# A change to a kernel

A Trainium2 kernel in raw Bass. Each change is traced through the code before it is run; then its result is given, and at the end why.

## The inputs

From the reference program:

~~~python
D_MODEL = 2048
BATCH = 1
SEQ = 256
DEPTH = 1
HEAD_DIM = 128
NSA_HEADS = 8
NSA_KV_HEADS = 2
CMP_LEN = 32
CMP_STRIDE = 16
CMP_HIDDEN = 2 * HEAD_DIM
SEL_BLOCK = 64
SEL_TOP_N = 16
NSA_WINDOW = 512
NSA_Q_CHUNK = 64
SWA_HEADS = 8
SWA_KV_HEADS = 2
SWA_WINDOW = 128
MOBA_HEADS = 8
MOBA_KV_HEADS = 2
MOBA_BLOCK = 256
MOBA_TOP_K = 3
MOBA_Q_CHUNK = 16
BAND_BLOCK = 128
N_BUCKETS = 32
BUCKET_MAX_DIST = 128
TOTAL_HEADS = NSA_HEADS + SWA_HEADS + MOBA_HEADS
N_BRANCHES = 3
MIX_WIDTH = NSA_HEADS * HEAD_DIM
D_FF = 4 * D_MODEL
RMS_EPS = 1e-6
NEG_INF = -1e30
FORCE_SCORE = 1e30
TINY = 1e-30
SPLIT_POINTS = tuple(int(v) for v in np.cumsum(SPLIT_SIZES)[:-1])
D_IN = sum(SPLIT_SIZES)
DEPTH_2 = 2
CHUNK = 64
Q_BLOCK = 128
NORM_EPS = 1e-6
A_HEADS = 8
A_HEAD_DIM = 128
IDX_HEADS = 16
IDX_DIM = 64
TOPK_MAX = 256
POOL_WINDOWS = (2, 4, 8, 16)
POOL_GROUP = 256
POOL_WIDTH = POOL_GROUP * len(POOL_WINDOWS)
C_HEADS = 8
Q_LORA = 512
KV_LORA = 256
QK_NOPE = 128
QK_ROPE = 64
def setup_inputs(seed=0):
    out = dict(first_inputs(seed))
    for name, value in second_inputs(seed + 1).items():
        if name != "x":
            out[name + "_2"] = value
    return out
def setup_inputs(seed=0):
    import zlib
    import numpy as np
    out = dict(_drawn_inputs(seed))
    spreads = {}
    factors = {'swa_sinks': 4.01,
     'norm_mix': 3.519,
     'q_norm_g_2': 8.0,
     'kv_norm_g_2': 4.335,
     'lru_ba_2': 200.0,
     'lru_bx_2': 153.408,
     'lru_conv_b_2': 64.0,
     'lru_wa_2': 35.768,
     'lru_lambda_2': 26.432,
     'lru_conv_w_2': 8.0,
     'lru_wx_2': 8.0}
    for name, (base, spread) in spreads.items():
        noise = np.random.default_rng([zlib.crc32(name.encode()), seed]).standard_normal(out[name].shape)
        drawn = base * np.exp(spread * noise) if base else spread * noise
        out[name] = jnp.asarray(drawn.astype(out[name].dtype))
    for name, factor in factors.items():
        out[name] = (out[name] * factor).astype(out[name].dtype)
    return out
~~~

## The kernel

This version passes the check below. Parts that the changes do not touch are left out, as marked.

~~~python
from contextlib import ExitStack
import numpy as np
import concourse.bass as bass
from concourse import mybir
F32 = mybir.dt.float32
F32R = mybir.dt.float32r
I32 = mybir.dt.int32
ALU = mybir.AluOpType
ACT = mybir.ActivationFunctionType
AX = mybir.AxisListType.X
P = 128
TOK = 256
D = 2048
# ... lines 14 to 19 left out
SPLIT = 4
# ... lines 21 to 23 left out
BW = 512
NCH = 8
BIAS_ROWS = 32
BIAS_IN = 16 * 2 * (P // BIAS_ROWS)
HEADS, KV = 8, 2
HD = 128
# ... lines 30 to 85 left out
def build_program(nc, d):
    with ExitStack() as ctx:
        def sb(name, shape, dt=F32):
            return ctx.enter_context(nc.sbuf_tensor(name, shape, dt))
        def sem(name):
            return ctx.enter_context(nc.semaphore(name))
        xres = sb("xres", [P, 2, D])
# ... lines 93 to 97 left out
        lh = (l_both[:, :, 0:TOK], l_both[:, :, TOK:2 * TOK])
# ... lines 99 to 104 left out
        ident = sb("ident_sb", [P, P])
# ... lines 106 to 112 left out
        main = sb("main", [P, 11136])
        ps = ctx.enter_context(nc.psum_tensor("ps", [P, 8, 512], F32))
        scr = nc.dram_tensor("bias_rows", [24, BIAS_ROWS, 384], F32, kind="Internal").ap()
        def view(tensor, off, *dims):
            n = int(np.prod(dims))
            v = tensor[:, off:off + n]
            if len(dims) == 2:
                v = v.rearrange("p (a b) -> p a b", a=dims[0])
            if len(dims) == 3:
                v = v.rearrange("p (a b c) -> p a b c", a=dims[0], b=dims[1])
            return v
        raw_in = [sem(f"raw_in{i}") for i in range(RING)]
        hi_done, lo_done, chunk_used = sem("hi_done"), sem("lo_done"), sem("chunk_used")
        acc_free = sem("acc_free")
        rows_ready = sem("rows_ready")
        tp_done, thi_done, lhs_ready = sem("tp_done"), sem("thi_done"), sem("lhs_ready")
        cleared = sem("cleared")
        thi_half, lhs_half = sem("thi_half"), sem("lhs_half")
# ... lines 131 to 136 stand in the diff
        cmp_sum = sem("cmp_sum")
        merged = sem("merged")
        dve_seq, squares_done, pool_seq = sem("dve_seq"), sem("squares_done"), sem("pool_seq")
        stat_v, stat_a = sem("stat_v"), sem("stat_a")
        tt_done, half_out, x_rows, xt_pe, xt_hi, xt_lo, norm_v = [sem(n) for n in (
            "tt_done", "half_out", "x_rows", "xt_pe", "xt_hi", "xt_lo", "norm_v")]
        post_v, post_a, next_v, next_a = [sem(n) for n in ("post_v", "post_a", "next_v", "next_a")]
        at_t, at_qk, at_s, at_l, at_mx, at_e, at_r, at_p = [sem("at_" + n) for n in ("t", "qk", "s", "l", "mx", "e", "r", "p")]
        at_pt, at_ptc, at_pv, at_pvg, at_ohi, at_o = [sem("at_" + n) for n in ("pt", "ptc", "pv", "pvg", "ohi", "o")]
        out_st = sem("out_st")
        pool_pe, pool_dve, pool_act, lru_pe, conv_ready = [sem(n) for n in ("pool_pe", "pool_dve", "pool_act", "lru_pe", "conv_ready")]
        sp_v, sp_a = sem("sp_v"), sem("sp_a")
        ix_rows, ix_t, ix_q, ix_s, ix_r, ix_d = [sem("ix_" + n) for n in ("rows", "t", "q", "s", "r", "d")]
        conv_a, conv_m, hid_hi, hid_ready = [sem(n) for n in ("conv_a", "conv_m", "hid_hi", "hid_ready")]
        aux_in, lru_v, lru_a, rope_v, rope_a = [sem(n) for n in ("aux_in", "lru_v", "lru_a", "rope_v", "rope_a")]
        mlp_a, mlp_hi, mlp_lo = sem("mlp_a"), sem("mlp_hi"), sem("mlp_lo")
        rb_v, rb_pe, rb_a, z_a, z_v, conv_z, conv_d = [sem(n) for n in ("rb_v", "rb_pe", "rb_a", "z_a", "z_v", "conv_z", "conv_d")]
        row0_pe, row0_free = [sem(n) for n in ("row0_pe", "row0_free")]
# ... lines 155 to 166 left out
        tp4 = ps[:, 4:6, :].rearrange("p a (b c) -> p (a b) c", b=2)
# ... lines 168 to 195 left out
        gwide = late[:, 0:D]
# ... lines 197 to 217 left out
        def load_block(sp, q, w, row0, col, width=BW, nch=NCH, k0=0, kt=2):
            for c in range(nch):
                rows = w[row0 + P * kt * c:row0 + P * kt * (c + 1), :]
# ... lines 221 to 224 left out
        def split_hi(act, q, ks):
            for k in ks:
# ... lines 227 to 232 left out
                nc.scalar.activation(w_hi[:, k % RING, 0:n], raw[:, k % RING, 0:n], ACT.Copy).then_inc(hi_done, 1)
# ... lines 234 to 258 left out
        def mm_half(pe, q, k, lhs, kts, out, tt, first, last, w=BW):
# ... lines 260 to 331 left out
        def turn(pe, t, rows, ready, n=4, tp=None):
# ... lines 333 to 366 left out
        def gains(name, layer=0):
            a = PACK[name] + 16 * layer
            return pk[:, a:a + 16]
# ... lines 370 to 398 left out
        def bank(T, kind, n):
# ... lines 400 to 402 left out
        def pe_attend(pe, us, n0, e0, g0, T, between=None):
# ... lines 404 to 450 left out
        def act_attend(act, us, n0, e0, g0, T, between=None):
            ends = [j for j, u in enumerate(us) if u.last]
            for i in range(len(us) + out_lag(T)):
# ... lines 454 to 476 left out
                if 0 <= j < len(us) and us[j].last:
                    u, g = us[j], g0 + ends.index(j)
                    act.wait_ge(at_pv, n0 + j + 1)
                    nc.scalar.activation(u.out[0], ps[:, bank(T, "bo", g), 0:TOK], ACT.Copy).then_inc(at_ohi, 1)
        def dve_attend(dve, us, n0, g0, T, chain, between=None, ahead=None):
            ends = [j for j, u in enumerate(us) if u.last]
            for i in range(len(us) + out_lag(T)):
# ... lines 484 to 519 left out
                if 0 <= j < len(us):
# ... lines 521 to 525 left out
                    nc.vector.tensor_copy(T["pt"][n % 2][0:kk, 0:w], ps[0:kk, bank(T, "bp", n), 0:w]).then_inc(at_ptc, 1)
# ... lines 527 to 544 left out
        parts_d = [view(main, a, 2, BW) for a in (3072, 8272, 9296)]
        PAD = 16
        pu, pa, pb = [view(late, 1088 * j, 4, PAD + TOK) for j in range(3)]
        pu1, pb1 = [view(m_rows[:, j], 0, 4, PAD + TOK) for j in range(2)]
        pool_out = ps[:, 6:8, :].rearrange("p a (b c) -> p (a b) c", b=2)
        inv_head = view(late, 3264, 4, PAD)
        score = late[:, 2944:3328]
        relu_h = [late[:, 3328 + 384 * j:3712 + 384 * j] for j in range(2)]
        sel_mask, lim = main[:, 4176:4560], main[:, 4560:4944]
        ki2, kiT = view(main, 10400, 2, P), main[:, 10656:10912]
        wi_s, top1, top0 = main[:, 10912:10944], main[:, 10944:10952], main[:, 10952:10960]
        macc = view(main, 0, 2, D)
        hid2 = view(main, 4096, 2, BW)
        z4 = view(main, 4096, 4, TOK)
        tp_first = ps[:, 2:4, :].rearrange("p a (b c) -> p (a b) c", b=2)
# ... lines 560 to 565 stand in the diff
        junk = [late[:, 2944 + BW * j:2944 + BW * (j + 1)] for j in range(2)]
        zc = view(main, 0, 2, CD_X)
        zx, zy = view(main, 1664, 2, 1024), view(main, 0, 2, BW)
        rr, ii = view(main, 1664, 8, TOK), view(main, 3712, 8, TOK)
        xin, xc = view(main, 5760, 8, 3 + TOK), view(main, 7832, 8, TOK)
        mul = view(main, 5760, 8, TOK)
        decay_a, gy = view(late, 0, 8, TOK), (view(late, 2048, 4, TOK), view(main, 3712, 4, TOK))
        zq, zkv = m_rows[:, :, 0:1536], l_rows[:, :, 1536:3584]
        parts_m = [macc[:, :, BW * b:BW * (b + 1)] for b in (1, 2, 3)]
        qrow, kr2, krT = m_rows[:, :, 3584:4096].rearrange("p t (h c) -> p t h c", h=8), view(cst, 0, 2, P), main[:, 10112:10368]
        krT = (krT, cst[:, 2 * P:4 * P])
        qrT = view(late, 3072, 4, TOK)
# ... lines 578 to 593 left out
        O2, O4, O6 = 2, 4, 6
        Q_AB, Q_ABO, Q_F0, Q_CD, Q_CDO, Q_F1 = 68, 79, 83, 107, 114, 118
        U_AB, U_ABO, U_F0, U_CD, U_CDO, U_F1 = 72, 83, 90, 114, 127, 134
# ... lines 597 to 600 left out
        ud = [Unit([zab[:, tt, HD * h:HD * (h + 1)] for tt in range(2)], [zab[:, tt, 1024 + HD * h:1024 + HD * (h + 1)] for tt in range(2)],
# ... lines 602 to 604 left out
        um = [Unit([zq[:, tt, 192 * h:192 * h + HD] for tt in range(2)], [zkv[:, tt, 256 * h:256 * h + HD] for tt in range(2)],
                   [zkv[:, tt, 256 * h + HD:256 * h + 2 * HD] for tt in range(2)], cmask2, (mh[0][:, h, :], mh[1][:, h, :]),
                   TD["qk"][h % 2][:, 0:TOK], TD["qk"][h % 2][:, TOK:2 * TOK], scale=SM_MLA,
                   rope=(qrT[:, h // 2, :], krT[h % 2]))
              for h in range(HEADS)]
        HALVES = [t + b for t in (0, T_O, T_X1) for b in range(4)] + [T_CD]
# ... lines 611 to 616 stand in the diff
        AB_BLOCKS += [(BW * j, BW) for j in range(6)]
        AB_POOL = 5
        CD_BLOCKS = ((0, 512), (512, 320), (832, 512), (1344, 512), (1856, 512), (2368, 512))
        CD_W, CD_QU, CD_Y1, CD_KU, CD_END = [O2 + n for n in (40, 42, 48, 56, 60)]
# ... lines 621 to 624 left out
        for b, plan in ((2, BOTH), (3, BOTH), (4, LAST)):
            s0 = sum(n is None for n, _ in A_ORDER)
# ... lines 627 to 636 left out
        AMID_A, AMID_B, AMID_C = (4, 1, 32), (36, 1, 48), (4, 2, 28)
        OUT_ORDER = [(b, 1) for b in (1, 2, 3)] + [(0, 1), (0, 0)] + [(b, 0) for b in (1, 2, 3)]
        OUT_PARTS, OUT_ENDS = 12, (20, 24, 28, 32)
        AMID_OUT = (0, 1, OUT_PARTS)
        R_M, R_AB, R_CD = 6, 11, 14
# ... lines 642 to 647 left out
        def _(sp):
# ... lines 649 to 655 left out
            sp.dma_start(ident[:], d["ident"]).then_inc(ident_in, 16)
            sp.dma_start(xres[:, :, 0:2 * P], x_cols(0, 2 * P)).then_inc(x_half, 16)
            sp.dma_start(pk[:, a:n], d["pack"][:, a:n]).then_inc(head_in, 16)
            sp.dma_start(raw[:, 0, 0:w], wi[0:P, c:c + w]).then_inc(w_first, 16)
            sp.dma_start(raw[:, 0, w:2 * w], wi[P:2 * P, c:c + w]).then_inc(raw_in[0], 16)
            sp.dma_start(xres[:, :, 2 * P:BW], x_cols(2 * P, BW)).then_inc(x_in[0], 16)
            sp.dma_start(raw[:, 1, 0:w], wi[2 * P:3 * P, c:c + w]).then_inc(w_second, 16)
            sp.dma_start(raw[:, 1, w:2 * w], wi[3 * P:4 * P, c:c + w]).then_inc(raw_in[1], 16)
            sp.dma_start(xres[:, :, BW:BW + 2 * P], x_cols(BW, BW + 2 * P)).then_inc(x_third, 16)
            load_block(sp, 0, wi, 4 * P, c, width=w, nch=1, k0=2)
            sp.dma_start(xres[:, :, BW + 2 * P:2 * BW], x_cols(BW + 2 * P, 2 * BW)).then_inc(x_in[1], 16)
# ... lines 667 to 672 left out
            for k in range(NCH, len(A_ORDER)):
                b, c = A_ORDER[k]
                if b is None:
                    rows = d["cmp_w1"][c // NCH][4 * P * (c % NCH):4 * P * (c % NCH + 1), :]
# ... lines 677 to 736 left out
            for tt in range(2):
                for h in range(2):
                    sp.wait_ge(x_rows, 24 + 4 * tt + 2 * h + 2)
                    sp.dma_start(d["out"][P * tt:P * (tt + 1), 2 * BW * h:2 * BW * (h + 1)],
                                 xres[:, tt, 2 * BW * h:2 * BW * (h + 1)]).then_inc(out_st, 16)
            sp.wait_ge(out_st, 64)
        @block.gpsimd
        def _(pool):
# ... lines 745 to 754 left out
            pool.dma_start(sinkb, d["swa_sinks"].to_broadcast([P, HEADS])).then_inc(small_in, 16)
# ... lines 756 to 759 left out
            pool.dma_start(scr, r_rows.unsqueeze(1).to_broadcast([24, BIAS_ROWS, 384])).then_inc(scr_st, 16)
# ... lines 761 to 776 left out
            pool.sem_inc(merged, 1)
            with pool.Fori(0, 2) as i:
                for e in range(2):
                    pool.wait_ge(acc_free, U_M + 8 + 2 * e + 2 + 4 * i)
                    o = main[:, bass.ds(2 * BW * e + 4 * BW * i, 2 * BW)].rearrange("p (t c) -> p t c", t=2)
                    nc.gpsimd.tensor_tensor(o, o, ybuf, ALU.add).then_inc(merged, 1)
            for n in range(4):
                pool.wait_ge(acc_free, U_M + 16 + 2 * n + 2)
                o = mix[n]
                nc.gpsimd.tensor_tensor(o, o, ybuf, ALU.add).then_inc(merged, 1)
            pool.wait_ge(chunk_used, 8 * Q_O)
            pool.dma_start(gwide, d["norm_final"].to_broadcast([P, D])).then_inc(gain_in, 16)
            pool.wait_ge(gain_in, 16)
            for b in range(4):
                pool.wait_ge(squares_done, 16 + 4 * b + 2)
# ... lines 792 to 800 stand in the diff
                    nc.gpsimd.tensor_tensor(o, o, g, ALU.mult).then_inc(merged, 1)
            def load_mixer_end(layer):
                pool.wait_ge(at_o, G_L if layer == 0 else G_ALL)
                pool.wait_ge(at_pv, N_L if layer == 0 else N_ALL)
                pool.dma_start(gpost_mix, d["mix_post"][layer:layer + 1, :].to_broadcast([P, D])).then_inc(gain_in, 16)
                pool.dma_start(fcw.rearrange("p a b -> p (a b)"), d["ffn_conv_w"][layer]).then_inc(gain_in, 16)
                pool.dma_start(fcb, d["ffn_conv_b"][layer]).then_inc(gain_in, 16)
            def load_ffn_gains(layer):
                pool.wait_ge(acc_free, (U_F0, U_F1)[layer])
                pool.dma_start(gpost_ffn, d["ffn_post"][layer:layer + 1, :].to_broadcast([P, D])).then_inc(gain_in, 16)
            pool.wait_ge(merged, 13)
# ... lines 812 to 814 left out
            pool.dma_start(inv_head.rearrange("p a b -> p (a b)"), d["inv_head"].to_broadcast([P, 64])).then_inc(aux_in, 16)
            pool.wait_ge(pool_dve, 2)
# ... lines 817 to 856 stand in the diff
            first_products(0, (0,), lh[1], w_hi)
# ... lines 858 to 865 stand in the diff
            turn_part(4, (x_third, 16)).then_inc(tp_half, 1)
            pe.wait_ge(thi_done, 1)
            pe.wait_ge(hi_first, 2)
            first_products(1, (0,), lh[0], w_hi)
            pe.wait_ge(lhs_ready, 1)
# ... lines 871 to 873 left out
            turn_part(6, (x_in[1], 16)).then_inc(tp_done, 1)
# ... lines 875 to 877 left out
            pe.wait_ge(lo_done, 2)
            first_products(1, (1,), lh[0], w_lo).then_inc(chunk_used, 1)
# ... lines 880 to 886 stand in the diff
            for c in range(3, NCH):
                if c % 2 == 0:
                    pe.wait_ge(lhs_half, c // 2 + 1)
                else:
                    pe.wait_ge(lhs_ready, c // 2 + 1)
# ... lines 892 to 909 left out
            def cmp_chunk(n, k):
                s, c = n // NCH, n % NCH
                if n == 0:
                    pe.wait_ge(lhs_ready, T_CMP + 1)
# ... lines 914 to 965 left out
            def merge_chunks(c0, c1):
                for c in range(c0, c1):
                    n, k = c // 12, c % 12
                    j = k if k < 8 else k - 8
                    rows, kts = lh if k < 8 else mh, (2 * j, 2 * j + 1)
# ... lines 971 to 1008 left out
            def mlp_group(q, u, r, first=False, last=False):
                for b in range(4):
                    hook = None
                    if first and b == 0:
                        def hook(c):
                            if c == 1:
                                turn(pe, T_O + 3, xres[:, :, 3 * BW:4 * BW], (acc_free, U_O + 4))
                    turned_block(pe, q + b, u + b, range(4) if b % 2 == 0 else range(4, 8), hook=hook,
                                 need=(lhs_ready, T_O) if first and b == 0 else None)
                for b in range(4):
                    hook = None
                    if last and b > 0:
                        def hook(b=b):
                            turn(pe, T_X1 + b - 1, xres[:, :, BW * (b - 1):BW * b], (merged, 9 + b))
# ... lines 1023 to 1029 stand in the diff
                pe.wait_ge(pool_dve, 1 + b)
                pe.wait_ge(raw_in[b], 16 * (Q_AB + AB_POOL + 1))
                pw = raw[:, b, :].rearrange("p (k c) -> p k c", k=4)
                for j in range(4):
                    o = (pool_out, tp4)[b][:, j, :]
# ... lines 1035 to 1041 left out
            def index_step(p):
                if p == 0:
                    pe.wait_ge(ix_rows, 1)
                    pe.wait_ge(pool_dve, 6)
                    pe.wait_ge(lhs_ready, T_PU + 2)
# ... lines 1047 to 1098 left out
            def mixer_out(q, o, u, r, us, n, e, g):
                pe_attend(pe, us, n, e, g, TD, lambda i: out_chunks(q, o, u, r, amid(AMID_OUT, i - 1), amid(AMID_OUT, i)))
                pe.wait_ge(at_qk, e + HEADS)
                out_chunks(q, o, u, r, OUT_PARTS, OUT_ENDS[0] - 4)
                pe.wait_ge(at_l, n + HEADS)
                pe.wait_ge(at_ptc, n + HEADS)
                pe.wait_ge(at_o, g + HEADS)
                out_chunks(q, o, u, r, OUT_ENDS[0] - 4, OUT_ENDS[2])
                pe.wait_ge(acc_free, u + 5)
# ... lines 1108 to 1143 left out
            def ffn(s, q, o, u, t, h, layer):
# ... lines 1145 to 1152 left out
                for g in range(2):
# ... lines 1154 to 1156 left out
                    if g == 0:
                        first_block(s, q, o, acc(0))
                        turned_block(pe, q + 1, u + 1, range(4, 8), k0=o, hook=first_turn)
                        pe.wait_ge(lhs_ready, t + 1)
# ... lines 1161 to 1219 left out
            pe.wait_ge(lhs_ready, T_CD + 2)
# ... lines 1221 to 1235 left out
            pe.wait_ge(lhs_ready, T_CD + 7)
# ... lines 1237 to 1242 left out
        def _(act):
# ... lines 1244 to 1255 left out
            def squares_m(b):
                for tt in range(2):
                    square(macc[:, tt, BW * b:BW * (b + 1)], ssp[:, tt, b:b + 1])
# ... lines 1259 to 1261 left out
            def scaled(b, u, used, dst, scale, par, w=BW, func=ACT.Copy, row0=None):
                act.wait_ge(*((chunk_used, used) if row0 is None else (row0_pe, row0)))
                for tt in range(2):
                    if tt == 1 and row0 is not None:
                        act.wait_ge(chunk_used, used)
                    i = nc.scalar.activation(dst(tt), acc(par, w)[:, tt, :], func, scale=scale[:, tt:tt + 1])
                    if tt == 0 and row0 is not None:
                        i.then_inc(row0_free, 1)
# ... lines 1270 to 1299 stand in the diff
                split_hi(act, 0, range(2 * j + 2, min(8, 2 * j + 4)))
            act.wait_ge(pack_in, 16)
            for j in range(4):
                split_hi(act, 0, (8 + j,))
                squares(xres[:, :, BW * j:BW * (j + 1)], j, ssp)
# ... lines 1305 to 1315 left out
            i.then_inc(thi_done, 1)
# ... lines 1317 to 1328 left out
            nc.scalar.activation(hgr.rearrange("p (s h) -> p s h", s=2), ps[0:60, 4:6, 0:256], ACT.Copy).then_inc(cmp_gelu, 1)
# ... lines 1330 to 1340 left out
            def bc_amid(plan, i):
                done, before = amid(plan, i - 1), amid(plan, i - 2)
# ... lines 1343 to 1355 left out
            def merge_amid(i):
                done, before = amid(AMID_C, i - 1), amid(AMID_C, i - 2) if i > 0 else 0
# ... lines 1358 to 1387 left out
            def mlp_group(q, u, r, last=False):
                for b in range(4):
# ... lines 1390 to 1392 left out
                    nc.scalar.activation(hid, ps[:, 4 * (b % 2):4 * (b % 2) + 4, TOK:2 * TOK], ACT.Copy).then_inc(mlp_a, 1)
                    split_hi(act, q + b, (12, 13))
                    act.wait_ge(rows_ready, r + b + 1)
                    nc.scalar.activation(mh[0][:, 4 * b:4 * b + 4, :], hid, ACT.Copy).then_inc(mlp_hi, 1)
# ... lines 1397 to 1457 left out
            def mixer_out(q, o, u, us, n, e, g):
                act_attend(act, us, n, e, g, TD, lambda i: split_hi(
                    act, q, range(o + (SPLIT if i == 0 else split_to(AMID_OUT, i - 1)), o + split_to(AMID_OUT, i))))
                at = split_to(AMID_OUT, HEADS + 3)
                for b, end in enumerate(OUT_ENDS[:3]):
                    to = end + SPLIT + b // 2 * 2
                    split_hi(act, q, range(o + at, o + to))
                    at = to
                    if b == 2:
                        sqrt_table()
                    act.wait_ge(acc_free, u + 3 + b + 1)
                    squares_m(b)
# ... lines 1470 to 1482 left out
            def x_hi(s, i, gain):
                b, tt = X_TURNS[i]
                act.wait_ge(xt_pe, 8 * s + i + 1)
                for j in range(4):
                    k = 4 * b + j
                    m = nc.scalar.activation(lh[0][:, k, P * tt:P * (tt + 1)], x_bank(i, j), ACT.Copy,
                                             scale=gain[:, k:k + 1])
# ... lines 1490 to 1512 left out
            def ffn(s, q, o, u, t, c0, layer):
                act.wait_ge(gain_in, 16 * (4 + 4 * layer))
                for g in range(2):
                    for j in range(4):
                        for val in range(2):
# ... lines 1518 to 1523 left out
                            else:
                                act.wait_ge(chunk_used, 8 * (q + b) + o + 8)
                                act.wait_ge(conv_d, cn)
                                nc.scalar.activation(z4, ps[:, 4 * val:4 * val + 4, TOK:2 * TOK], ACT.Copy).then_inc(z_a, 1)
# ... lines 1528 to 1541 left out
                            i.then_inc(thi_done if b == 0 else conv_z, 1)
                            split_hi(act, q + b, (o + 14, o + 15))
                            if b == 0:
                                act.wait_ge(rb_pe, layer + 1)
                                nc.scalar.activation(rbc, ps[:, 0, 0:TOK], ACT.Copy).then_inc(rb_a, 1)
                            if val:
                                n = (cn + 1) // 2
                                act.wait_ge(conv_ready, n)
                                nc.scalar.activation(mh[0][:, 4 * j:4 * j + 4, :], cg, ACT.Copy).then_inc(hid_hi, 1)
# ... lines 1551 to 1580 left out
            def splits(k0, k1):
                split_hi(act, Q_CD, range(O2 + k0, O2 + k1))
            def evict(n, used, dst, scale="rstd", w=BW, row0=None):
                scaled(0, 0, 8 * Q_CD + O2 + used, dst, ST[scale], (U_CD + n) % 2, w=w, row0=row0)
            def turned(t, to, func=ACT.Copy):
                act.wait_ge(tp_done, t + 1)
                nc.scalar.activation(to, tp4, func).then_inc(thi_done, 1)
# ... lines 1588 to 1607 left out
            nc.scalar.activation(half, ang, ACT.Sin, scale=0.5).then_inc(rope_a, 1)
# ... lines 1609 to 1621 left out
            lru_gates(3)
            splits(45, 48)
            act.wait_ge(tp_done, T_CD + 5)
# ... lines 1625 to 1636 stand in the diff
            nc.scalar.activation(mul, mul, ACT.Sqrt, scale=-1.0).then_inc(lru_a, 1)
            splits(53, 57)
            turned(T_CD + 5, qrT)
            def evict_kv(n):
                evict(9 + n, 57 + n, lambda tt: zkv[:, tt, BW * n:BW * (n + 1)], "rkv", row0=R_CD if n == 3 else None)
# ... lines 1642 to 1646 left out
            nc.scalar.activation(mh[0][:, 8:12, :], xc[:, 0:4, :], ACT.Copy).then_inc(lru_a, 1)
# ... lines 1648 to 1655 left out
            nc.scalar.activation(mh[0][:, 12:16, :], xc[:, 4:8, :], ACT.Copy).then_inc(lru_a, 1)
# ... lines 1657 to 1663 left out
        def _(dve):
            seq = [0]
            def chain(i):
                seq[0] += 1
                i.then_inc(dve_seq, 1)
                dve.wait_ge(dve_seq, seq[0])
# ... lines 1670 to 1676 left out
            def bias_rows():
# ... lines 1678 to 1680 left out
                nc.vector.tensor_tensor(tbc.rearrange("p h (s c) -> p h s c", s=2),
                                        ps[:, 7, 0:256].rearrange("p (s c h) -> p h s c", s=2, h=HEADS)[:, :, :, 0:N_CMP],
                                        ccon[:, 0:30].rearrange("p (s c) -> p s c", s=2).unsqueeze(1).to_broadcast([P, HEADS, 2, N_CMP]), ALU.add)
# ... lines 1684 to 1688 left out
            def windows():
                dve.wait_ge(tp_done, T_CMP + 1)
                for x in range(4):
                    a = tp4[:, x, 0:1]
                    win = bass.AP(a.tensor, a.offset, [a.ap[0], [1, CMP_LEN], [CMP_STRIDE, N_CMP]])
# ... lines 1694 to 1699 stand in the diff
                    s = slice(N_CMP * (x % 2), N_CMP * (x % 2 + 1))
# ... lines 1701 to 1708 stand in the diff
            def first_w_lo(k, j, done):
# ... lines 1710 to 1732 stand in the diff
                split_lo(dve, 0, range(2 * j + 2, min(8, 2 * j + 4)))
            dve.wait_ge(pack_in, 16)
# ... lines 1735 to 1788 left out
            def merge_ended(i):
                done, before = amid(AMID_C, i - 1), amid(AMID_C, i - 2) if i > 0 else 0
# ... lines 1791 to 1801 left out
            def branch_unit(q, e, u, dst, merges=None):
# ... lines 1803 to 1805 left out
                if merges is not None:
                    wait(dve, merged, merges)
# ... lines 1808 to 1890 left out
            def pool_sums(b):
                dve.wait_ge(aux_in, 16)
                dve.wait_ge(thi_done, T_PU + b + 1)
                dve.sem_inc(lhs_ready, 1)
# ... lines 1895 to 1978 left out
            def last_half(s, u, par, tt, old, gpost):
                if tt == 0:
                    dve.wait_ge(tt_done, s + 1)
                    dve.wait_ge(acc_free, u)
                    dve.wait_ge(gain_in, 16 * GAINS_IN[s])
                o = macc[:, tt, 3 * BW:4 * BW]
# ... lines 1985 to 1987 left out
                i = nc.vector.tensor_tensor(hid2[:, tt, :], o, gpost[:, 3 * BW:4 * BW], ALU.mult)
# ... lines 1989 to 1991 left out
                    chain(i)
            def post_rstd(s, tt):
# ... lines 1994 to 2003 stand in the diff
                for j in range(4):
                    k = 4 * b + j
# ... lines 2006 to 2012 left out
            def seam(s, q, o, k0, u, par, old, gpost, gain):
# ... lines 2014 to 2041 left out
                dve.wait_ge(squares_done, SQ_POST[s] + 16)
                chain(nc.vector.tensor_reduce(ST["tmp2"], ssp2, AX, ALU.add))
# ... lines 2044 to 2050 stand in the diff
                        n, to = done // 4 - 1, parts[done // 4 - 1]
                        if n < 2:
                            dve.wait_ge(row0_pe, r + n + 1)
                            nc.vector.tensor_copy(to[:, 0, :], acc(0)[:, 0, :]).then_inc(row0_free, 1)
                            dve.wait_ge(chunk_used, 8 * q + o + done)
                            nc.vector.tensor_copy(to[:, 1, :], acc(0)[:, 1, :]).then_inc(acc_free, 1)
                        else:
                            dve.wait_ge(chunk_used, 8 * q + o + done)
                            nc.vector.tensor_copy(to, acc(0)).then_inc(acc_free, 1)
                def out_amid(i):
                    split_lo(dve, q, range(o + (SPLIT if i == 0 else split_to(AMID_OUT, i - 1)), o + split_to(AMID_OUT, i)))
                dve_attend(dve, us, n, g, TD, chain, out_amid, out_ended)
                out_ended(HEADS + 4)
                out_amid(HEADS + 4)
                at = split_to(AMID_OUT, HEADS + 4)
                for b, end in enumerate(OUT_ENDS[:3]):
                    to = end + SPLIT + b // 2 * 2
                    split_lo(dve, q, range(o + at, o + to))
                    at = to
                    dve.wait_ge(chunk_used, 8 * q + o + end)
                    dve.wait_ge(acc_free, u + 3 + b)
                    to, a = macc[:, :, BW * b:BW * (b + 1)], acc((3 + b) % 2)
                    if b == 0:
# ... lines 2074 to 2079 stand in the diff
                for tt in range(2):
                    i = nc.vector.tensor_copy(rb[:, tt, :], ST["rstd"][:, tt:tt + 1].to_broadcast([P, P]))
                i.then_inc(rb_v, 1)
                for g in range(2):
                    for j in range(4):
                        for val in range(2):
# ... lines 2086 to 2088 left out
                            if b > 0:
# ... lines 2090 to 2094 left out
                                nc.vector.tensor_tensor(z4, z4, rbc.unsqueeze(1).to_broadcast([P, 4, TOK]), ALU.mult).then_inc(z_v, 1)
                            split_lo(dve, q + b, (o + 12, o + 13))
                            dst, z = cv if val else cg, tp_first if b == 0 else z4
                            dve.wait_ge(*((thi_done, t + 1) if b == 0 else (conv_z, cn - layer)))
# ... lines 2099 to 2107 left out
                            if b == 0:
                                dve.wait_ge(conv_d, cn + 1)
                                dve.sem_inc(lhs_ready, 1)
# ... lines 2111 to 2120 left out
                    for b in range(4):
                        x = q + 12 * g + 8 + b
                        if g == 1 and b == 3:
                            continue
                        split_lo(dve, x, range(o + 8, o + 12))
# ... lines 2126 to 2132 stand in the diff
            def tap(c, n):
                a = PACK["lru_w"] + 8 * c + n
                return pk[:, a:a + 1]
# ... lines 2136 to 2157 left out
            def splits(k0, k1):
                split_lo(dve, Q_CD, range(O2 + k0, O2 + k1))
            def taken(t):
                dve.wait_ge(thi_done, t + 1)
                dve.sem_inc(lhs_ready, 1)
# ... lines 2163 to 2177 left out
            def rotate(x1, x2, c, s, t1, t2, y1, y2, done):
# ... lines 2179 to 2183 left out
                y2(t1, t2, ALU.add).then_inc(done, 1)
# ... lines 2185 to 2242 left out
            dve.wait_ge(thi_done, T_CD + 8)
            dve.sem_inc(lhs_ready, 1)
            nc.vector.tensor_tensor(xc[:, 4:8, :], xc[:, 4:8, :], gy[1], ALU.mult).then_inc(lru_v, 1)
# ... lines 2246 to 2252 stand in the diff
            for tt in range(2):
                if tt == 1:
                    dve.wait_ge(chunk_used, 8 * (Q_F1 + 23) + O6 + 8)
                last_half(3, U_F1 + 23, (U_F1 + 3) % 2, tt, macc3, gpost_ffn)
# ... lines 2257 to 2301 left out
~~~

## The check

Each version is built for the chip and then run in the instruction-level simulator with its race detector on. The run must end, and the outputs must be finite and agree with the reference within bounds. A version can fail by a data race, a semaphore race, a deadlock, NaN or inf, wrong values, a read of memory that it has not written, or a refusal by the build. The simulator fills memory that was never written with NaN and refuses most reads of bytes that still belong to an earlier tile.

## Change 1, to the kernel above

~~~diff
--- before.py
+++ after.py
@@ -131,6 +131,8 @@
         x_in = [sem(f"x_in{i}") for i in range(4)]
         x_half, x_third, tp_half, w_first, w_second, hi_first, lo_first, pack_in = [
             sem(n) for n in ("x_half", "x_third", "tp_half", "w_first", "w_second", "hi_first", "lo_first", "pack_in")]
+        zeros_in, tp_tile, first_row = sem("zeros_in"), sem("tp_tile"), sem("first_row")
+        zeros = main[:, 0:P]
         head_in, ident_in, small_in, tb_in, scr_st, gain_in = sem("head_in"), sem("ident_in"), sem("small_in"), sem("tb_in"), sem("scr_st"), sem("gain_in")
         setup_pe, setup_dve = sem("setup_pe"), sem("setup_dve")
         cw_ready, cmp_gelu, cmp_pe, cmp_done = sem("cw_ready"), sem("cmp_gelu"), sem("cmp_pe"), sem("cmp_done")
@@ -560,6 +562,7 @@
         rb, rbc = view(main, 9472, 2, P), main[:, 9728:9984]
         FFN_ACC = ((0, 1, 2, 3), (0, 2, 3, 1))
         cg, cv = view(main, 5120, 4, TOK), view(main, 6144, 4, TOK)
+        scaled2 = view(main, 5120, 2, BW)
         fcw, fcb = view(main, 7168, 3, 64), main[:, 7360:7424]
         gpost_ffn = main[:, 7424:7424 + D]
         gpost_mix = late[:, 0:D]
@@ -611,6 +614,7 @@
         X_TURNS = [(0, 0), (1, 0), (0, 1), (1, 1), (2, 0), (2, 1), (3, 0), (3, 1)]
         SQ_POST, SQ_NEXT = (32, 48, 68, 84), (40, 56, 76)
         GAINS_IN = (4, 5, 8, 9)
+        SCALED = (2, 3, 2, 3)
         N_D, N_L, N_ALL = N_END, N_END + 8, N_END + 16
         G_D, G_L, G_ALL = G_END, G_END + 8, G_END + 16
         AB_BLOCKS = [(AB_KI + AB_TAIL * j, AB_TAIL) for j in range(3)] + [(AB_QI + BW * j, BW) for j in range(2)]
@@ -792,9 +796,9 @@
                 o = xres[:, :, BW * b:BW * (b + 1)]
                 g = gwide[:, BW * b:BW * (b + 1)].unsqueeze(1).to_broadcast([P, 2, BW])
                 nc.gpsimd.tensor_tensor(o, o, g, ALU.mult).then_inc(merged, 1)
-            def scaled_out(squares0, gwide, gains_in):
+            def scaled_out(squares0, gwide, gains_in, blocks):
                 pool.wait_ge(*gains_in)
-                for b in range(3):
+                for b in range(blocks):
                     pool.wait_ge(squares_done, squares0 + 2 * b + 2)
                     o = macc[:, :, BW * b:BW * (b + 1)]
                     g = gwide[:, BW * b:BW * (b + 1)].unsqueeze(1).to_broadcast([P, 2, BW])
@@ -817,40 +821,46 @@
             pool.dma_start(lim, d["chunk_lim"]).then_inc(aux_in, 16)
             pool_attend(pool, ud, N_D, TD)
             load_mixer_end(0)
-            scaled_out(32, gpost_mix, (gain_in, 16 * 4))
+            scaled_out(32, gpost_mix, (gain_in, 16 * 4), SCALED[0])
             load_ffn_gains(0)
-            scaled_out(48, gpost_ffn, (gain_in, 16 * 5))
+            scaled_out(48, gpost_ffn, (gain_in, 16 * 5), SCALED[1])
             pool.dma_start(cmask2, d["chunk_mask"]).then_inc(aux_in, 16)
             pool.dma_start(pos_i[:], d["positions"]).then_inc(aux_in, 16)
             pool.dma_start(freq_sb, d["freq"].to_broadcast([P, 32])).then_inc(aux_in, 16)
             pool_attend(pool, um, N_L, TD)
             load_mixer_end(1)
-            scaled_out(68, gpost_mix, (gain_in, 16 * 8))
+            scaled_out(68, gpost_mix, (gain_in, 16 * 8), SCALED[2])
             load_ffn_gains(1)
-            scaled_out(84, gpost_ffn, (gain_in, 16 * 9))
+            scaled_out(84, gpost_ffn, (gain_in, 16 * 9), SCALED[3])
         @block.tensor
         def _(pe):
-            pe.wait_ge(ident_in, 16)
-            def warm(n):
+            def warm(n, rows):
                 for j in range(n):
-                    nc.tensor.transpose(ps[:, 7, P * (j % 4):P * (j % 4 + 1)], ident[:], ident[:])
+                    nc.tensor.matmul(ps[:, 7, P * (j % 4):P * (j % 4 + 1)], rows, rows, start=True, stop=True)
             def turn_x(j):
                 turn(pe, j, xres[:, :, BW * j:BW * (j + 1)], (x_in[j], 16))
+            def turn_tile(j):
+                for tt in range(2):
+                    m = nc.tensor.transpose(tp4[:, j % 4, tt * P:(tt + 1) * P], xres[:, tt, j * P:(j + 1) * P], ident[:])
+                return m
             def turn_part(j0, in_):
                 pe.wait_ge(*in_)
-                for j in (j0, j0 + 1):
-                    for tt in range(2):
-                        m = nc.tensor.transpose(tp4[:, j % 4, tt * P:(tt + 1) * P], xres[:, tt, j * P:(j + 1) * P], ident[:])
-                return m
+                turn_tile(j0)
+                return turn_tile(j0 + 1)
             def first_products(k, js, xs, w, first=False):
                 for j in js:
                     for tt in range(2):
                         m = nc.tensor.matmul(acc(0)[:, tt, :], xs[:, 2 * k + j, tt * P:(tt + 1) * P], w[:, k, BW * j:BW * (j + 1)],
                                              start=first, stop=False)
                 return m
-            warm(10)
-            turn_part(0, (x_half, 16)).then_inc(tp_half, 1)
-            pe.wait_ge(thi_half, 1)
+            pe.wait_ge(zeros_in, 1)
+            warm(15, zeros)
+            pe.wait_ge(ident_in, 16)
+            pe.wait_ge(x_half, 16)
+            turn_tile(0).then_inc(tp_tile, 1)
+            turn_tile(1).then_inc(tp_half, 1)
+            warm(6, ident[:])
+            pe.wait_ge(first_row, 1)
             pe.wait_ge(hi_first, 1)
             first_products(0, (0,), lh[0], w_hi, first=True)
             pe.wait_ge(lhs_half, 1)
@@ -858,8 +868,10 @@
             pe.wait_ge(lo_first, 1)
             first_products(0, (0,), lh[0], w_lo)
             turn_part(2, (x_in[0], 16)).then_inc(tp_done, 1)
+            pe.wait_ge(thi_half, 1)
             pe.wait_ge(hi_done, 1)
             first_products(0, (1,), lh[0], w_hi)
+            pe.wait_ge(lhs_half, 2)
             first_products(0, (1,), lh[1], w_hi)
             pe.wait_ge(lo_done, 1)
             first_products(0, (1,), lh[0], w_lo).then_inc(chunk_used, 1)
@@ -880,7 +892,7 @@
             pe.wait_ge(thi_half, 2)
             pe.wait_ge(hi_done, 3)
             first_products(2, (0, 1), lh[0], w_hi)
-            pe.wait_ge(lhs_half, 2)
+            pe.wait_ge(lhs_half, 3)
             first_products(2, (0, 1), lh[1], w_hi)
             pe.wait_ge(lo_done, 3)
             first_products(2, (0, 1), lh[0], w_lo).then_inc(chunk_used, 1)
@@ -1023,7 +1035,7 @@
                     mm_block(pe, q + 4 + b, u + 4 + b, O_ACC[b] if last else b, mh, need=(mlp_lo, r + 1) if b == 0 else None,
                              hook=hook, hook_at=3)
             mlp_group(Q_MLP, U_MLP, 0, first=True)
-            with pe.Fori(1, 3) as g:
+            for g in (1, 2):
                 mlp_group(Q_MLP + 8 * g, U_MLP + 8 * g, 4 * g)
             mlp_group(Q_MLP + 24, U_MLP + 24, 12, last=True)
             def pool_product(b):
@@ -1270,30 +1282,30 @@
                 i.then_inc(acc_free, 1)
             act.wait_ge(ident_in, 16)
             nc.scalar.activation(st[:, 82:83], ident[:, 0:1], ACT.Copy)
-            def first_hi(j, done):
-                for k in (j, j + 1):
+            def first_hi(js, done):
+                for k in js:
                     i = nc.scalar.activation(lh[0][:, k, :], tp4[:, k % 4, :], ACT.Copy, scale=gains("norm_mix")[:, k:k + 1])
                 i.then_inc(done, 1)
             def first_w_hi(k, j, done):
                 nc.scalar.activation(w_hi[:, k, BW * j:BW * (j + 1)], raw[:, k, BW * j:BW * (j + 1)], ACT.Copy).then_inc(done, 1)
+            act.wait_ge(w_first, 16)
+            first_w_hi(0, 0, hi_first)
             act.wait_ge(head_in, 16)
             act.wait_ge(tp_half, 1)
-            first_hi(0, thi_half)
-            act.wait_ge(w_first, 16)
-            first_w_hi(0, 0, hi_first)
+            first_hi((1,), thi_half)
             act.wait_ge(raw_in[0], 16)
             first_w_hi(0, 1, hi_done)
             act.wait_ge(w_second, 16)
             first_w_hi(1, 0, hi_first)
             act.wait_ge(tp_done, 1)
-            first_hi(2, thi_done)
+            first_hi((2, 3), thi_done)
             act.wait_ge(raw_in[1], 16)
             first_w_hi(1, 1, hi_done)
             act.wait_ge(tp_half, 2)
-            first_hi(4, thi_half)
+            first_hi((4, 5), thi_half)
             split_hi(act, 0, (2,))
             act.wait_ge(tp_done, 2)
-            first_hi(6, thi_done)
+            first_hi((6, 7), thi_done)
             split_hi(act, 0, range(3, 6))
             for j in range(2, 4):
                 turn_hi(act, j, tiles(lh, 4 * j), gains("norm_mix")[:, 4 * j:4 * j + 4])
@@ -1625,12 +1637,13 @@
             nc.scalar.activation(krT[0][0:ROPE, :], tp4[0:ROPE, 0, :], ACT.Copy)
             nc.scalar.activation(krT[1][ROPE:P, :], tp4[ROPE:P, 0, :], ACT.Copy).then_inc(thi_done, 1)
             evict(5, 44, lambda tt: zq[:, tt, 0:BW], "rq")
+            splits(48, 49)
             lru_exp()
-            splits(48, 49)
+            splits(49, 50)
             evict(6, 46, lambda tt: zq[:, tt, BW:2 * BW], "rq")
-            splits(49, 50)
+            splits(50, 51)
             lru_tanh()
-            splits(50, 52)
+            splits(51, 52)
             evict(7, 48, lambda tt: zq[:, tt, 2 * BW:3 * BW], "rq")
             splits(52, 53)
             act.wait_ge(lru_v, 3)
@@ -1694,6 +1707,7 @@
                     i = nc.vector.tensor_tensor(cwin[x].rearrange("p (l c) -> p l c", l=CMP_LEN), win,
                                                 post[:, x // 2, :].unsqueeze(2).to_broadcast([P, CMP_LEN, N_CMP]), ALU.add)
                 i.then_inc(cw_ready, 1)
+            nc.vector.memset(zeros, 0.0).then_inc(zeros_in, 1)
             def windows_lo():
                 dve.wait_ge(thi_done, T_CMP + 1)
                 for x in range(4):
@@ -1701,8 +1715,8 @@
                     i = nc.vector.tensor_tensor(ch[1][:, x // 2, :, s], cwin[x].rearrange("p (l c) -> p l c", l=CMP_LEN),
                                                 ch[0][:, x // 2, :, s].bitcast(F32), ALU.subtract)
                 i.then_inc(lhs_ready, 1)
-            def first_lo(j, done):
-                for k in (j, j + 1):
+            def first_lo(js, done):
+                for k in js:
                     i = nc.vector.scalar_tensor_tensor(lh[1][:, k, :], tp4[:, k % 4, :], gains("norm_mix")[:, k:k + 1],
                                                        lh[0][:, k, :].bitcast(F32), ALU.mult, ALU.subtract)
                 i.then_inc(done, 1)
@@ -1710,23 +1724,27 @@
                 nc.vector.tensor_tensor(w_lo[:, k, BW * j:BW * (j + 1)], raw[:, k, BW * j:BW * (j + 1)],
                                         w_hi[:, k, BW * j:BW * (j + 1)].bitcast(F32), ALU.subtract).then_inc(done, 1)
             dve.wait_ge(head_in, 16)
-            dve.wait_ge(thi_half, 1)
-            first_lo(0, lhs_half)
+            dve.wait_ge(tp_tile, 1)
+            nc.vector.tensor_scalar(lh[0][:, 0, :], tp4[:, 0, :], gains("norm_mix")[:, 0:1], None, ALU.mult).then_inc(first_row, 1)
+            dve.wait_ge(first_row, 1)
+            first_lo((0,), lhs_half)
             dve.wait_ge(hi_first, 1)
             first_w_lo(0, 0, lo_first)
+            dve.wait_ge(thi_half, 1)
+            first_lo((1,), lhs_half)
             dve.wait_ge(hi_done, 1)
             first_w_lo(0, 1, lo_done)
             dve.wait_ge(hi_first, 2)
             first_w_lo(1, 0, lo_first)
             dve.wait_ge(thi_done, 1)
-            first_lo(2, lhs_ready)
+            first_lo((2, 3), lhs_ready)
             dve.wait_ge(hi_done, 2)
             first_w_lo(1, 1, lo_done)
             dve.wait_ge(thi_half, 2)
-            first_lo(4, lhs_half)
+            first_lo((4, 5), lhs_half)
             split_lo(dve, 0, (2,))
             dve.wait_ge(thi_done, 2)
-            first_lo(6, lhs_ready)
+            first_lo((6, 7), lhs_ready)
             split_lo(dve, 0, range(3, 6))
             for j in range(2, 4):
                 turn_lo(dve, j, tiles(lh, 4 * j), gains("norm_mix")[:, 4 * j:4 * j + 4])
@@ -1994,10 +2012,15 @@
                 dve.wait_ge(post_a, 2 * s + tt + 1)
                 chain(nc.vector.reciprocal(ST["tmp1"][:, tt:tt + 1], ST["root2"][:, tt:tt + 1]))
             def normed(s, b, tt):
-                if b < 3:
-                    dve.wait_ge(merged, 13 + 3 * s + b + 1)
+                if b < SCALED[s]:
+                    dve.wait_ge(merged, 13 + sum(SCALED[:s]) + b + 1)
                 o = xres[:, tt, BW * b:BW * (b + 1)]
-                m = macc[:, tt, BW * b:BW * (b + 1)] if b < 3 else hid2[:, tt, :]
+                if b == 3:
+                    m = hid2[:, tt, :]
+                elif b < SCALED[s]:
+                    m = macc[:, tt, BW * b:BW * (b + 1)]
+                else:
+                    m = scaled2[:, tt, :]
                 nc.vector.scalar_tensor_tensor(o, m, ST["tmp1"][:, tt:tt + 1], o, ALU.mult, ALU.add).then_inc(x_rows, 1)
             def x_lo(s, i, gain):
                 b, tt = X_TURNS[i]
@@ -2044,7 +2067,7 @@
                 nc.vector.tensor_scalar(ST["tmp2"], ST["tmp2"], EPS, None, ALU.add).then_inc(next_v, 1)
                 dve.wait_ge(next_a, s + 1)
                 nc.vector.reciprocal(ST["rstd"], ST["root"]).then_inc(norm_v, 1)
-            def mixer_out(q, o, u, r, us, n, g, parts):
+            def mixer_out(q, o, u, r, us, n, g, parts, gains_in):
                 def out_ended(i):
                     done = amid(AMID_OUT, i - 1)
                     if i > 0 and done % 4 == 0 and done > amid(AMID_OUT, i - 2):
@@ -2074,6 +2097,10 @@
                         nc.vector.tensor_copy(to, a).then_inc(acc_free, 1)
                     else:
                         nc.vector.tensor_tensor(to, a, parts[b - 1], ALU.add).then_inc(acc_free, 1)
+                    if b == 2:
+                        dve.wait_ge(gain_in, 16 * gains_in)
+                        dve.wait_ge(acc_free, u + 4 + b)
+                        chain(nc.vector.tensor_tensor(scaled2, to, gpost_mix[:, BW * b:BW * (b + 1)].unsqueeze(1).to_broadcast([P, 2, BW]), ALU.mult))
             def ffn(q, o, u, t, c0, layer):
                 dve.wait_ge(gain_in, 16 * (4 + 4 * layer))
                 dve.wait_ge(norm_v, 2 * layer + 1)
@@ -2126,7 +2153,7 @@
                         store_m(8 * x + o + 8, u + 12 * g + 8 + b, FFN_ACC[g][b], b, g == 1)
                         split_lo(dve, x, range(o + 12, o + 16))
             macc3 = macc[:, :, 3 * BW:4 * BW]
-            mixer_out(Q_ABO, O2, U_ABO, R_AB, ud, N_D, G_D, parts_d)
+            mixer_out(Q_ABO, O2, U_ABO, R_AB, ud, N_D, G_D, parts_d, GAINS_IN[0])
             seam(0, Q_F0, O2, 2, U_ABO + 6, 0, parts_d[2], gpost_mix, gains("ffn_pre"))
             ffn(Q_F0, O2, U_F0, T_F0, 0, 0)
             seam(1, Q_CD, O2, 0, U_F0 + 23, (U_F0 + 3) % 2, macc3, gpost_ffn, gains("mix_pre", 1))
@@ -2246,7 +2273,7 @@
             splits(62, 64)
             dve.wait_ge(lru_a, 9)
             nc.vector.tensor_tensor(mh[1][:, 12:16, :], xc[:, 4:8, :], mh[0][:, 12:16, :].bitcast(F32), ALU.subtract).then_inc(lru_v, 1)
-            mixer_out(Q_CDO, O6, U_CDO, R_CD, um, N_L, G_L, parts_m)
+            mixer_out(Q_CDO, O6, U_CDO, R_CD, um, N_L, G_L, parts_m, GAINS_IN[2])
             seam(2, Q_F1, O6, 2, U_CDO + 6, 0, parts_m[2], gpost_mix, gains("ffn_pre", 1))
             ffn(Q_F1, O6, U_F1, T_F1, 16, 1)
             post_sums(3)
~~~

### Trace

1. The hunks in order.
- New semaphores `zeros_in`, `tp_tile`, `first_row`, and `zeros = main[:, 0:P]`.
- `scaled2 = view(main, 5120, 2, BW)`, columns 5120 to 6143.
- `SCALED = (2, 3, 2, 3)`; `scaled_out` takes a block count (`merged`, `squares_done`).
- PE start: warm matmuls into bank 7, `turn_tile`, `tp_tile` after tile 0, `tp_half` after tile 1, new waits on `first_row`, `thi_half` and `lhs_half`.
- Chunk 2 waits `lhs_half` 3 instead of 2.
- `pe.Fori(1, 3)` is unrolled in Python.
- ACT start: `first_hi` takes a tuple; tile 0 leaves ACT; the first weight split moves forward.
- ACT `splits` are regrouped around `lru_exp` and `lru_tanh`.
- DVE start: memset of `zeros`; tile 0 hi by `tensor_scalar`; `first_lo` takes tuples.
- `normed` chooses among `hid2`, `macc` and `scaled2`; `mixer_out` gains `gains_in` and a multiply at b == 2.

2. `zeros`. DVE runs `memset(zeros, 0.0).then_inc(zeros_in, 1)` and PE runs `pe.wait_ge(zeros_in, 1)` before `warm(15, zeros)`. The first read is therefore ordered after the write. The operands are fp32 SBUF [P,128], and the output is 128 fp32 columns inside bank 7, which is legal. The next writer of main columns 0 to 127 is in lines left out. Bank 7 was already the warm target, and `tp4` is banks 4 and 5, so the warm writes do not touch the turned tiles.

3. Where do tiles 0 and 1 of the first turn lie? `tp4 = ps[:, 4:6, :].rearrange("p a (b c) -> p (a b) c", b=2)` gives index 2a + b with c = 256. Tile 0 is bank 4 columns 0 to 255, and tile 1 is bank 4 columns 256 to 511. Tiles 2 and 3 are bank 5. Tiles 0 and 1 share a bank on all four quadrants.

4. PE now issues `turn_tile(0).then_inc(tp_tile, 1)` and then, with no wait between, `turn_tile(1).then_inc(tp_half, 1)`. The second call writes bank 4 with two transposes. DVE runs `dve.wait_ge(tp_tile, 1)` and then `tensor_scalar(lh[0][:, 0, :], tp4[:, 0, :], ...)`, a read of bank 4. Does anything hold that read until tile 1 is written? The only other DVE wait before it is `head_in` 16, a DMA of `pack` columns. That count says nothing about PE's second turn. PE does not wait for `first_row` until after both turns and `warm(6, ident[:])`.

5. The read of tile 0 and the write of tile 1 are thus unordered in the same bank and the same quadrants. The Trainium skill, page "PSUM — Partial Sum Buffer", says that TensorE writing and VectorE reading one bank × quadrant at once is a collision even at disjoint columns, and that the hardware does not arbitrate. The byte ranges differ, but the bank does not. The suspicion does not close.

6. The same bank has a second pair. ACT waits `tp_half` 1 and then reads `tp4[:, 1, :]` in `first_hi((1,), thi_half)`. DVE reads `tp4[:, 0, :]` in the `tensor_scalar` and again in `first_lo((0,), lhs_half)`. DVE waits `thi_half` 1 only after those. Before the change DVE waited `thi_half` 1 ahead of `first_lo(0, ...)`, so the two engines took bank 4 in turn. Now two readers on different engines are unordered in bank 4. The same page counts reads against reads.

7. The counts of `lhs_half`. DVE gives 1 after tile 0, 2 after tile 1 and 3 after tiles 4 and 5. PE waits 1 for the first cross product, 2 for `first_products(0, (1,), lh[1], w_hi)` and 3 at chunk 2. These agree. Next is the unchanged loop `for c in range(3, NCH)` with `pe.wait_ge(lhs_half, c // 2 + 1)` for even c: c = 4 waits 3 and c = 6 waits 4.

8. In the old code the printed increments gave 1 and 2, and c = 4 needed 3. A third and a fourth increment must therefore come from left-out code, for tiles 8, 9 and 12, 13, or the old kernel would hang. After the change the value 3 is already reached by `first_lo((4, 5), lhs_half)`, and PE has waited for it at chunk 2. The wait at c = 4 holds nothing.

9. Could another wait protect chunk 4, which reads tiles 8 and 9 of `lh`? Lo weights do not: DVE runs `split_lo(dve, 0, range(3, 6))` before `turn_lo` for j = 2, so `lo_done` 5 precedes those tiles. ACT likewise splits 3 to 5 before `turn_hi`. PE lines 892 to 909 are left out, so a further wait there is not excluded. By the printed lines, c = 4 and c = 6 each wait one increment too few, which points to an unordered read of `lh[0]` and `lh[1]`. It comes later than the bank 4 pair.

10. `thi_half` is 1 after tile 1 and 2 after tiles 4 and 5, matching PE's waits. `first_row` 1 orders PE's read of `lh[0][:, 0, :]` and DVE's own reread through `dve.wait_ge(first_row, 1)`. `hi_first` 1 now comes from ACT before `head_in`, and it needs only `w_first`. No circle appears: PE turns need only DMAs, and DVE needs `tp_tile`.

11. `merged`. The base is 13. Stages add 2, 3, 2, 3, and `normed` waits `13 + sum(SCALED[:s]) + b + 1`: s = 0 gives 14, 15; s = 1 gives 16 to 18; s = 2 gives 19, 20; s = 3 gives 21 to 23. These match Pool's order.

12. `scaled2`. It spans 5120 to 6143, past `hid2` (4096 to 5119) and `macc` (to 4095). DVE writes it after `gain_in` 64 in layer 0, which is the final-norm gain plus the three of `load_mixer_end(0)`. Layer 1 waits 128. `dve.wait_ge(acc_free, u + 4 + b)` is u + 6, DVE's own count after b = 2, so it orders the read of `to`. It shares columns with `cg`, whose first writer in `ffn`, ACT, follows DVE's `seam` through `norm_v`. In layer 1 `mul` and `xin` share the columns, and their printed uses precede `mixer_out`.

13. The unrolled loop passes g = 1, 2 into the same `mlp_group` expressions, with the same trips as `Fori(1, 3)`. The `splits` regrouping covers 48 to 51 once each in order, so `hi_done` still advances chunk by chunk.

14. Ranking. The bank 4 overlap of step 5 is met first, at the very start, and nothing printed orders it. The reader pair of step 6 follows at once, then the stale `lhs_half` threshold of step 8. All are unordered accesses to the same memory. The forecast is that the race detector stops this version with a data race, first as a PSUM bank conflict on bank 4 between PE's `turn_tile(1)` and DVE's `tensor_scalar`.

Verdict before the run: it fails with a data race (chance of passing: 4 in 100).

### Result

The version failed with a data race.

~~~text
PsumBankConflict: PSUM bank conflict (core 0): DVE READ(ps) and the earlier PE WRITE(ps) both use PSUM bank 4, partitions 0-31, and nothing orders them: the earlier instruction is PE instruction #19 and engine DVE is only synchronized with PE instructions through #17.
Prior Instruction I-3098 :  PE Matmult out=[dt.float32@ps_set+2432:[[4096, 128], [1, 128]]] in=[dt.float32@ident_sb_set:[[128, 128], [1, 128]], dt.float32@xres_set+2176:[[4096, 128], [1, 128]]] start_tensor_calc=True stop_tensor_calc=True is_transpose=True tile_size=(128, 128) tile_position=(0, 0)  update:S[tp_half]++1
Current Instruction I-22640 : DVE TensorScalarPtr wait:S[tp_tile]>=1 out=[dt.float32r@l_both_set:[[8192, 128], [1, 256]]] in=[dt.float32@ps_set+2048:[[4096, 128], [1, 256]], dt.float32@pk_sb_set:[[182, 128], [1, 1]]] op0=AluOpType.mult reverse0=False op1=AluOpType.bypass reverse1=False apply_transpose=False is_tensor_scalar_addr=False is_scalar_tensor_tensor=False is_tensor_tensor_scan=False negate_second_output=False  update:S[first_row]++1
~~~

## Trying a fix

Steps 4 and 5 found it: PE #19 is the second transpose of `turn_tile(1)` (+2432), while DVE's `tp_tile` wait covers only #17, the end of tile 0 (+2048), both in bank 4. A separate bank cures this and step 6; step 8's count is mended too.

~~~diff
--- before.py
+++ after.py
@@ -168,4 +168,5 @@
         decay = st[:, 72:80]
         tp4 = ps[:, 4:6, :].rearrange("p a (b c) -> p (a b) c", b=2)
+        first_tp = [ps[:, 6, 0:TOK]] + [tp4[:, k % 4, :] for k in range(1, 8)]
         def acc(par, w=BW):
             return ps[:, 2 * par:2 * par + 2, 0:w]
@@ -842,5 +843,5 @@
             def turn_tile(j):
                 for tt in range(2):
-                    m = nc.tensor.transpose(tp4[:, j % 4, tt * P:(tt + 1) * P], xres[:, tt, j * P:(j + 1) * P], ident[:])
+                    m = nc.tensor.transpose(first_tp[j][:, tt * P:(tt + 1) * P], xres[:, tt, j * P:(j + 1) * P], ident[:])
                 return m
             def turn_part(j0, in_):
@@ -864,5 +865,5 @@
             pe.wait_ge(hi_first, 1)
             first_products(0, (0,), lh[0], w_hi, first=True)
-            pe.wait_ge(lhs_half, 1)
+            pe.wait_ge(first_row, 2)
             first_products(0, (0,), lh[1], w_hi)
             pe.wait_ge(lo_first, 1)
@@ -872,5 +873,5 @@
             pe.wait_ge(hi_done, 1)
             first_products(0, (1,), lh[0], w_hi)
-            pe.wait_ge(lhs_half, 2)
+            pe.wait_ge(lhs_half, 1)
             first_products(0, (1,), lh[1], w_hi)
             pe.wait_ge(lo_done, 1)
@@ -893,5 +894,5 @@
             pe.wait_ge(hi_done, 3)
             first_products(2, (0, 1), lh[0], w_hi)
-            pe.wait_ge(lhs_half, 3)
+            pe.wait_ge(lhs_half, 2)
             first_products(2, (0, 1), lh[1], w_hi)
             pe.wait_ge(lo_done, 3)
@@ -1718,5 +1719,5 @@
             def first_lo(js, done):
                 for k in js:
-                    i = nc.vector.scalar_tensor_tensor(lh[1][:, k, :], tp4[:, k % 4, :], gains("norm_mix")[:, k:k + 1],
+                    i = nc.vector.scalar_tensor_tensor(lh[1][:, k, :], first_tp[k], gains("norm_mix")[:, k:k + 1],
                                                        lh[0][:, k, :].bitcast(F32), ALU.mult, ALU.subtract)
                 i.then_inc(done, 1)
@@ -1726,7 +1727,7 @@
             dve.wait_ge(head_in, 16)
             dve.wait_ge(tp_tile, 1)
-            nc.vector.tensor_scalar(lh[0][:, 0, :], tp4[:, 0, :], gains("norm_mix")[:, 0:1], None, ALU.mult).then_inc(first_row, 1)
+            nc.vector.tensor_scalar(lh[0][:, 0, :], first_tp[0], gains("norm_mix")[:, 0:1], None, ALU.mult).then_inc(first_row, 1)
             dve.wait_ge(first_row, 1)
-            first_lo((0,), lhs_half)
+            first_lo((0,), first_row)
             dve.wait_ge(hi_first, 1)
             first_w_lo(0, 0, lo_first)
~~~

Tile 0 sits alone in bank 6, so DVE's two reads meet neither PE's tile 1 nor ACT's read in bank 4. PE waits for `first_row` 2 before later work, likely covering later bank 6 writers. `lhs_half` regains its old counts, so the loop's thresholds fit again. Remaining risks are left-out early users of bank 6 or of `zeros` columns, and a hidden fault around `scaled2`. Chance of passing: 77 in 100.

The patched version passed the check.

The pass confirms that tile 0 in bank 6 removes the reported conflict, and the check found no fault in left-out users of bank 6 or in `scaled2`; the patched version was not run on a chip. The patch cures the fault and keeps DVE's early start on tile 0, at the price of bank 6 at the start. The restored `lhs_half` counts were not tested alone, so step 8's race stays unproven.

## Why change 1 failed

The rule comes from the Trainium skill's PSUM page: two engines on one bank and quadrant must be ordered, even at disjoint columns. In the passing kernel, `turn_part(0, ...)` raised `tp_half` after both tiles; ACT waited for it, and DVE waited for `thi_half` 1 from ACT.

A chip would be exposed to harm when the accesses overlap: that page reports error 1004 and wrong data for colliding reads. Not run here.

The trace in hindsight. Steps 3 to 5 decided it. Step 10 is false in "PE turns need only DMAs": they also follow `pe.wait_ge(zeros_in, 1)`, raised by DVE's memset, and the turns from tile 2 on also follow PE's waits on `first_row`, `hi_first`, `lhs_half` and `lo_first`. No printed wait closes a circle through these. Its claim that `hi_first` 1 "needs only `w_first`" is false too: `act.wait_ge(ident_in, 16)` stands before it on ACT. That is also a DMA count, so it closes no circle.

Step 6's second pair, ACT on tile 1 against DVE on tile 0, is not in the message. It holds by the code; in the patched version the two tiles lie in different banks.

Steps 8 and 9 rested on left-out increments and PE waits. The failing code's printed `lhs_half` increments reach 3, the value that c = 4 waits for. The patched version moves tile 0's increment to `first_row`, so tiles 4 and 5 bring 2 again. That removes the suspicion, but no run shows a race there. The pass leaves no checker fault in the `scaled2` and `merged` changes of steps 11 and 12.

To carry over. When one semaphore for a pair of PSUM tiles is split so that a reader starts after the first tile, check whether the second tile's write, or another engine's read or write, falls in the bank and a quadrant of that read with nothing to order the two. If the split adds an increment to a counted semaphore, recount every later threshold on it.
